# Group-norm square sum of the SSD branch moved from a plain fp32 matmul to split f32r matmuls, with the buffers, constants and semaphores it needs

A Trainium2 kernel in raw Bass, reviewed for correctness before it was run.

## The reference

~~~python
import math
import jax, jax.numpy as jnp
from jax import lax
import numpy as np
D_MODEL = 2048
BATCH = 1
SEQ = 256
DEPTH = 1
ATTN_HEADS = 16
ATTN_HEAD_DIM = 128
ATTN_W = ATTN_HEADS * ATTN_HEAD_DIM
SSM_HEADS = 32
SSM_HEAD_DIM = 64
SSM_W = SSM_HEADS * SSM_HEAD_DIM
MIX_W = ATTN_W + SSM_W
SSM_GROUPS = 8
SSM_HEADS_PER_GROUP = SSM_HEADS // SSM_GROUPS
SSM_STATE = 128
CONV_WIDTH = 5
CONV_DIM = SSM_W + 2 * SSM_GROUPS * SSM_STATE
CHUNK = 128
IN_W = 3 * ATTN_W + SSM_W + CONV_DIM + 2 * SSM_HEADS
DILATED_PATTERNS = ((128, 1), (512, 4), (2048, 16))
BLK = 64
NUM_BUCKETS = 32
MAX_DISTANCE = 1024
NEG_INF = -1e30
D_FF = 4 * D_MODEL
EPS = 1e-6
kernel_name = "hybrid_dilated_attn_ssd_block"
def rms_norm(x, g):
    xf = x.astype(jnp.float32)
    y = xf * lax.rsqrt(jnp.mean(xf * xf, axis=-1, keepdims=True) + EPS)
    return (y * g.astype(jnp.float32)).astype(x.dtype)
def t5_bucket(rel):
    nb = NUM_BUCKETS // 2
    max_exact = nb // 2
    ret = (rel > 0).astype(jnp.int32) * nb
    n = jnp.abs(rel)
    nf = jnp.maximum(n, 1).astype(jnp.float32)
    large = max_exact + (jnp.log(nf / max_exact) / math.log(MAX_DISTANCE / max_exact)
                         * (nb - max_exact)).astype(jnp.int32)
    large = jnp.minimum(large, nb - 1)
    return ret + jnp.where(n < max_exact, n, large)
def dilated_window_attention(q, k, v, rel_bias, window, dilation):
    b, S, H, e = q.shape
    half = window // (2 * dilation)
    L = S // dilation
    nb = -(-L // BLK)
    Lp = nb * BLK
    def to_sub(t):
        t = t.reshape(b, L, dilation, H, e).transpose(0, 2, 3, 1, 4)
        return jnp.pad(t, ((0, 0), (0, 0), (0, 0), (0, Lp - L), (0, 0)))
    def windows(t):
        tp = jnp.pad(to_sub(t), ((0, 0), (0, 0), (0, 0), (BLK, BLK), (0, 0)))
        tp = tp.reshape(b, dilation, H, nb + 2, BLK, e)
        return jnp.concatenate([tp[:, :, :, :-2], tp[:, :, :, 1:-1], tp[:, :, :, 2:]], axis=-2)
    qs = to_sub(q).reshape(b, dilation, H, nb, BLK, e)
    kw, vw = windows(k), windows(v)
    s_idx = jnp.arange(BLK)[:, None]
    t_idx = jnp.arange(3 * BLK)[None, :]
    rel = t_idx - BLK - s_idx
    bias = rel_bias[t5_bucket(rel * dilation)].transpose(2, 0, 1)
    key_pos = jnp.arange(nb)[:, None] * BLK + t_idx - BLK
    valid = (jnp.abs(rel) <= half)[None] & ((key_pos >= 0) & (key_pos < L))[:, None, :]
    scale = 1.0 / math.sqrt(e)
    logits = jnp.einsum('bdhnqe,bdhnke->bdhnqk', qs, kw).astype(jnp.float32) * scale
    logits = logits + bias[:, None].astype(jnp.float32)
    logits = jnp.where(valid, logits, NEG_INF)
    m = jnp.max(logits, axis=-1, keepdims=True)
    p = jnp.exp(logits - m)
    den = jnp.sum(p, axis=-1)
    o = jnp.einsum('bdhnqk,bdhnke->bdhnqe', p, vw.astype(jnp.float32)) / den[..., None]
    lse = m[..., 0] + jnp.log(den)
    o = o.reshape(b, dilation, H, Lp, e)[:, :, :, :L].transpose(0, 3, 1, 2, 4).reshape(b, S, H, e)
    lse = lse.reshape(b, dilation, H, Lp)[:, :, :, :L].transpose(0, 3, 1, 2).reshape(b, S, H)
    return o, lse
def segsum(a):
    T = a.shape[-1]
    cs = jnp.cumsum(a, axis=-1)
    diff = cs[..., :, None] - cs[..., None, :]
    return jnp.where(jnp.tril(jnp.ones((T, T), dtype=bool)), diff, -jnp.inf)
def ssd_chunked(x, dt, A, Bm, Cm):
    b, L, g, h, p = x.shape
    n = Bm.shape[-1]
    nc = L // CHUNK
    xc = (x.astype(jnp.float32) * dt[..., None]).reshape(b, nc, CHUNK, g, h, p)
    Bc = Bm.reshape(b, nc, CHUNK, g, n)
    Cc = Cm.reshape(b, nc, CHUNK, g, n)
    ac = (dt * A).reshape(b, nc, CHUNK, g, h).transpose(0, 3, 4, 1, 2)
    a_cum = jnp.cumsum(ac, axis=-1)
    Lmat = jnp.exp(segsum(ac))
    cb = jnp.einsum('bclgn,bcsgn->bgcls', Cc, Bc)
    y_diag = jnp.einsum('bgcls,bghcls,bcsghp->bclghp', cb, Lmat, xc)
    decay_states = jnp.exp(a_cum[..., -1:] - a_cum)
    states = jnp.einsum('bclgn,bghcl,bclghp->bcghpn', Bc, decay_states, xc)
    states = jnp.concatenate([jnp.zeros_like(states[:, :1]), states], axis=1)
    a_last = jnp.pad(a_cum[..., -1], ((0, 0), (0, 0), (0, 0), (1, 0)))
    chunk_decay = jnp.exp(segsum(a_last))
    states = jnp.einsum('bghzc,bcghpn->bzghpn', chunk_decay, states)[:, :-1]
    y_off = jnp.einsum('bclgn,bcghpn,bghcl->bclghp', Cc, states, jnp.exp(a_cum))
    return (y_diag + y_off).reshape(b, L, g, h, p).astype(x.dtype)
def ssd_mixer(z, xbc, dt_raw, conv_w, conv_b, dt_bias, a_log, d_skip, norm_g):
    b, S, _ = xbc.shape
    pad = CONV_WIDTH // 2
    xbc = lax.conv_general_dilated(xbc, conv_w[:, None, :], window_strides=(1,),
                                   padding=[(pad, pad)], dimension_numbers=('NWC', 'WIO', 'NWC'),
                                   feature_group_count=CONV_DIM) + conv_b
    xbc = jax.nn.silu(xbc)
    gn = SSM_GROUPS * SSM_STATE
    xs = xbc[..., :SSM_W].reshape(b, S, SSM_GROUPS, SSM_HEADS_PER_GROUP, SSM_HEAD_DIM)
    Bm = xbc[..., SSM_W:SSM_W + gn].reshape(b, S, SSM_GROUPS, SSM_STATE)
    Cm = xbc[..., SSM_W + gn:].reshape(b, S, SSM_GROUPS, SSM_STATE)
    dt = jax.nn.softplus(dt_raw.astype(jnp.float32).reshape(b, S, 2, SSM_GROUPS, SSM_HEADS_PER_GROUP)
                         + dt_bias.astype(jnp.float32).reshape(2, SSM_GROUPS, SSM_HEADS_PER_GROUP))
    A = -jnp.exp(a_log.astype(jnp.float32)).reshape(2, SSM_GROUPS, SSM_HEADS_PER_GROUP)
    flip = lambda t: t[:, ::-1]
    y_fwd = ssd_chunked(xs, dt[:, :, 0], A[0], Bm, Cm)
    y_bwd = flip(ssd_chunked(flip(xs), flip(dt[:, :, 1]), A[1], flip(Bm), flip(Cm)))
    y = y_fwd + y_bwd + xs * d_skip.reshape(SSM_GROUPS, SSM_HEADS_PER_GROUP)[..., None]
    y = y.reshape(b, S, SSM_W) * jax.nn.silu(z)
    y = rms_norm(y.reshape(b, S, SSM_GROUPS, SSM_W // SSM_GROUPS),
                 norm_g.reshape(SSM_GROUPS, SSM_W // SSM_GROUPS))
    return y.reshape(b, S, SSM_W)
def setup_inputs(seed: int = 0) -> dict:
    key = jax.random.key(seed)
    ks = jax.random.split(key, 20)
    f32 = jnp.float32
    nrm = lambda k, shape, s: jax.random.normal(k, shape, f32) * s
    dt0 = jnp.exp(jax.random.uniform(ks[8], (DEPTH, 2, SSM_HEADS), f32,
                                     math.log(1e-3), math.log(1e-1)))
    return {
        "x": nrm(ks[0], (BATCH, SEQ, D_MODEL), 1.0),
        "norm_mix_g": 1.0 + nrm(ks[1], (DEPTH, D_MODEL), 0.02),
        "w_in": nrm(ks[2], (DEPTH, D_MODEL, IN_W), D_MODEL ** -0.5),
        "q_norm_g": 1.0 + nrm(ks[3], (DEPTH, ATTN_HEAD_DIM), 0.02),
        "k_norm_g": 1.0 + nrm(ks[4], (DEPTH, ATTN_HEAD_DIM), 0.02),
        "rel_bias": nrm(ks[5], (NUM_BUCKETS, ATTN_HEADS), 0.5),
        "conv_w": nrm(ks[6], (DEPTH, CONV_WIDTH, CONV_DIM), CONV_WIDTH ** -0.5),
        "conv_b": nrm(ks[7], (DEPTH, CONV_DIM), 0.01),
        "dt_bias": dt0 + jnp.log(-jnp.expm1(-dt0)),
        "a_log": jnp.log(jax.random.uniform(ks[9], (DEPTH, 2, SSM_HEADS), f32, 1.0, 16.0)),
        "d_skip": 1.0 + nrm(ks[10], (DEPTH, SSM_HEADS), 0.1),
        "ssd_norm_g": 1.0 + nrm(ks[11], (DEPTH, SSM_W), 0.02),
        "w_out": nrm(ks[12], (DEPTH, MIX_W, D_MODEL), MIX_W ** -0.5),
        "norm_mlp_g": 1.0 + nrm(ks[13], (DEPTH, D_MODEL), 0.02),
        "w_up": nrm(ks[14], (DEPTH, D_MODEL, D_FF), D_MODEL ** -0.5),
        "w_down": nrm(ks[15], (DEPTH, D_FF, D_MODEL), D_FF ** -0.5),
    }
def reference(x, norm_mix_g, w_in, q_norm_g, k_norm_g, rel_bias, conv_w, conv_b, dt_bias,
              a_log, d_skip, ssd_norm_g, w_out, norm_mlp_g, w_up, w_down):
    b, S, _ = x.shape
    splits = np.cumsum([ATTN_W, ATTN_W, ATTN_W, SSM_W, CONV_DIM]).tolist()
    for layer in range(DEPTH):
        h = rms_norm(x, norm_mix_g[layer])
        u = h @ w_in[layer]
        q, k, v, z, xbc, dt_raw = jnp.split(u, splits, axis=-1)
        heads = lambda t: t.reshape(b, S, ATTN_HEADS, ATTN_HEAD_DIM)
        q = rms_norm(heads(q), q_norm_g[layer])
        k = rms_norm(heads(k), k_norm_g[layer])
        v = heads(v)
        outs, lses = [], []
        for window, dilation in DILATED_PATTERNS:
            o, lse = dilated_window_attention(q, k, v, rel_bias, window, dilation)
            outs.append(o)
            lses.append(lse)
        wts = jax.nn.softmax(jnp.stack(lses, axis=0), axis=0)
        attn = jnp.sum(wts[..., None] * jnp.stack(outs, axis=0), axis=0)
        attn = attn.astype(x.dtype).reshape(b, S, ATTN_W)
        ssd = ssd_mixer(z, xbc, dt_raw, conv_w[layer], conv_b[layer], dt_bias[layer],
                        a_log[layer], d_skip[layer], ssd_norm_g[layer])
        x = x + jnp.concatenate([attn, ssd], axis=-1) @ w_out[layer]
        hm = rms_norm(x, norm_mlp_g[layer]) @ w_up[layer]
        x = x + jnp.square(jax.nn.relu(hm)) @ w_down[layer]
    return x
_drawn_inputs = setup_inputs
def setup_inputs(seed=0):
    import zlib
    import numpy as np
    out = dict(_drawn_inputs(seed))
    spreads = {}
    factors = {'norm_mix_g': 2.921,
     'q_norm_g': 8.0,
     'k_norm_g': 8.0,
     'conv_b': 5.512,
     'ssd_norm_g': 4.533,
     'norm_mlp_g': 3.404}
    for name, (base, spread) in spreads.items():
        noise = np.random.default_rng([zlib.crc32(name.encode()), seed]).standard_normal(out[name].shape)
        drawn = base * np.exp(spread * noise) if base else spread * noise
        out[name] = __import__('jax').numpy.asarray(drawn.astype(out[name].dtype))
    for name, factor in factors.items():
        out[name] = (out[name] * factor).astype(out[name].dtype)
    return out
~~~

## The kernel before

This version passed the check below.

Parts that the change does not touch are left out, as marked.

~~~python
import math
from contextlib import ExitStack
import numpy as np
import concourse.bass as bass
from concourse import mybir
P = 128
SEQ, D_MODEL, D_FF = 256, 2048, 8192
HEADS, HEAD_DIM = 16, 128
SSM_HEADS, SSM_DIM, GROUPS = 32, 64, 8
PER_GROUP = SSM_HEADS // GROUPS
CONV_DIM = 4096
TAPS = 5
IN_W = 12352
BUCKETS = 32
EPS = 1e-6
PATTERNS = ((128, 1), (512, 4), (2048, 16))
TT = SEQ // P
UNIT = 512
KT = 16
CH = 8
KC = KT // CH
RING = 4
X_SPLIT = 1280
DVE_CHUNKS = (3, 7)
POOL_CHUNKS = tuple(j for j in range(CH) if j not in DVE_CHUNKS)
WIN = 3 * CH
LEAD = 3
COL_Q, COL_K, COL_V, COL_Z, COL_X = 0, 2048, 4096, 6144, 8192
COL_B, COL_C, COL_DT = 10240, 11264, 12288
GROUP_SLOT = (0, 12)
CONV_SLOTS = {0: (0, 1), 1: (2,), 6: (3,), 7: (4,)}
ROW = 384
# ... lines 33 to 47 left out
def build(nc, x, norm_mix_g, w_in, q_norm_g, k_norm_g, rel_bias, conv_w, conv_b, dt_bias, a_log,
          d_skip, ssd_norm_g, w_out, norm_mlp_g, w_up, w_down, bias_table, out):
    f32, f32r = mybir.dt.float32, mybir.dt.float32r
    ALU, ACT, AX = mybir.AluOpType, mybir.ActivationFunctionType, mybir.AxisListType
# ... lines 52 to 59 left out
    rel_rows = nc.dram_tensor("rel_rows", [HEADS, 512], f32).ap()
    rel_tiles = nc.dram_tensor("rel_tiles", [P, HEADS, ROW], f32).ap()
    decay_rows = nc.dram_tensor("decay_rows", [64, SEQ], f32).ap()
    with ctx:
        words = (nc.sbuf_usable_end - nc.sbuf_base - 64) // 32 * 8
        ctx.enter_context(nc.sbuf_tensor("arena", [P, words], f32))
# ... lines 66 to 70 left out
            if at is None:
                top[0] += (size + 31) // 32 * 32
                assert top[0] <= end, (name, top[0], end)
            return nc.alloc_sbuf_tensor_at(name, shape, dt, offset=offset)
        act_base = top[0]
        actT_hi = place("actT_hi", [P, KT, SEQ], f32r)
        actT_lo = place("actT_lo", [P, KT, SEQ], f32r)
        xres = place("xres", [P, 4, TT, UNIT], f32, at=act_base)
        cat_base = top[0]
        cat_hi = place("cat_hi", [P, 2 * KT, SEQ], f32r)
        cat_lo = place("cat_lo", [P, 2 * KT, SEQ], f32r)
        hid_hi = place("hid_hi", [P, KT, SEQ], f32r, at=cat_base)
        hid_lo = place("hid_lo", [P, KT, SEQ], f32r, at=cat_base + KT * SEQ * 4)
        raw = [place(f"raw{j}", [P, KC, UNIT]) for j in range(CH)]
        w_hi = [place(f"w_hi{j}", [P, KC, UNIT], f32r) for j in range(RING)]
        w_lo = [place(f"w_lo{j}", [P, KC, UNIT], f32r) for j in range(RING)]
        ident = place("ident", [P, P])
        ones = place("ones", [P, P])
        parA = place("parA", [P, P])
        parB = place("parB", [P, 114])
        gqk = place("gqk", [P, 1])
        small = place("small", [P, 48])
        halfneg = place("halfneg", [P, 8])
        dskip = place("dskip", [P, 16])
        dskip_all = place("dskip_all", [P, SSM_HEADS])
        tokp = place("tokp", [P, 5, 64])
        phase = top[0]
        x_in = place("x_in", [P, TT, D_MODEL], at=cat_base)
        junk = place("junk", [P, D_MODEL], at=cat_base + 16384)
        rowsA = place("rowsA", [P, P], at=cat_base + 24576)
        rowsB = place("rowsB", [114, P], at=cat_base + 25088)
        relw = place("relw", [BUCKETS + 1, HEADS], at=cat_base + 25600)
        reltab = place("reltab", [BUCKETS + 1, 512], at=cat_base + 25664)
        relout = place("relout", [HEADS, 512], at=cat_base + 27712)
        junk2 = place("junk2", [P, D_MODEL], at=phase + 16384)
        rs_row = place("rs_row", [P, SEQ], at=phase + 24576)
        rs_diag = place("rs_diag", [P, TT, P], at=phase + 25600)
        xg = [place(f"xg{i}", [P, KC, SEQ], at=phase + 2048 * i) for i in range(2)]
        ssd = [cat_base, cat_base + 16384, cat_base + 32768, cat_base + 32768 + 16384]
        def at_of(cursor, size):
            offset = cursor[0]
            cursor[0] += size
            return offset
        lo1 = [cat_base + 32768]
        dt_raw = place("dt_raw", [P, KT, 64], at=at_of(lo1, 4096))
        dt_hi = place("dt_hi", [P, KT, 64], f32r, at=at_of(lo1, 4096))
        dt_lo = place("dt_lo", [P, KT, 64], f32r, at=at_of(lo1, 4096))
        lo2 = [cat_base + 32768]
        gate_t = place("gate_t", [P, 2, SEQ], at=at_of(lo2, 2048))
        gate = place("gate", [P, 2, SEQ], at=at_of(lo2, 2048))
        gate_sq = place("gate_sq", [P, 2, SEQ], at=at_of(lo2, 2048))
        xtok = place("xtok", [P, TT, SEQ], at=at_of(lo2, 2048))
        mean_sq = place("mean_sq", [P, SEQ], at=at_of(lo2, 1024))
        log_ms = place("log_ms", [P, SEQ], at=at_of(lo2, 1024))
        rnorm = place("rnorm", [P, SEQ], at=at_of(lo2, 1024))
        newton = place("newton", [P, SEQ], at=at_of(lo2, 1024))
        gate_n = gate_t
        hi1 = [phase + 4096]
        mask = place("mask", [P, 6, P], at=at_of(hi1, 3072))
        cbm = place("cbm", [P, 6, P], at=at_of(hi1, 3072))
        mix = [place(f"mix{i}", [P, 6, P], at=at_of(hi1, 3072)) for i in range(PER_GROUP)]
        decay = place("decay", [P, 2, PER_GROUP, SEQ], at=at_of(hi1, 8192))
        zs = place("zs", [P, 4, SEQ], at=at_of(hi1, 4096))
        conv_in = place("conv_in", [P, 2, 4, SEQ + 4], at=at_of(hi1, 8320))
        assert hi1[0] <= end, (hi1[0], end)
        lo3 = [cat_base]
        conv = place("conv", [P, 4, SEQ], at=at_of(lo3, 4096))
        conv_t = place("conv_t", [P, 4, SEQ], at=at_of(lo3, 4096))
        xbc = place("xbc", [P, 4, SEQ], at=at_of(lo3, 4096))
        lo4 = [cat_base + 32768 + 16384]
        dtv = {n: place("dt_" + n, [64, SEQ], at=at_of(lo4, 1024))
               for n in ("v", "e", "r", "z", "z2", "p", "soft", "a")}
        prefix = place("prefix", [64, TT, P + 1], at=at_of(lo4, 1088))
        dt_rows = place("dt_rows", [64, 5, P], at=at_of(lo4, 2560))
        dtcol = place("dtcol", [64, 8], at=at_of(lo4, 64))
        one_row = place("one_row", [64, P], at=at_of(lo4, 512))
        qk_n = [place(n, [P, TT, UNIT], at=cat_base + 32768 * i + 12288) for i, n in enumerate(("q_n", "k_n"))]
        att = [phase]
        sq_tmp = place("sq_tmp", [P, TT, UNIT], at=at_of(att, 4096))
        v_hi, v_lo = (place(n, [P, TT, UNIT], f32r, at=at_of(att, 4096)) for n in ("v_hi", "v_lo"))
        qkT_hi, qkT_lo = (place(n, [P, 4, 2, SEQ], f32r, at=at_of(att, 8192)) for n in ("qkT_hi", "qkT_lo"))
        bias_t = [place(f"bias_t{i}", [P, ROW], at=at_of(att, 4 * ROW)) for i in range(2)]
        prob = [place(f"prob{i}", [P, TT, SEQ], at=at_of(att, 2048)) for i in range(2)]
        pT_hi, pT_lo = (place(n, [P, TT, SEQ], f32r, at=at_of(att, 2048)) for n in ("pT_hi", "pT_lo"))
# ... lines 155 to 158 left out
        acc = place("acc", [P, 4, TT, UNIT], at=at_of(mlp, 16384))
        sq_junk = place("sq_junk", [P, UNIT], at=at_of(mlp, 2048))
        relu_t = place("relu_t", [P, 4, SEQ], at=at_of(mlp, 4096))
        relu_sq = place("relu_sq", [P, 4, SEQ], at=at_of(mlp, 4096))
        ssum = place("ssum", [P, TT, 4], at=at_of(mlp, 32))
        inv_ms = place("inv_ms", [P, 3, TT], at=at_of(mlp, 32))
        assert mlp[0] <= end
        psum = ctx.enter_context(nc.psum_tensor("psum", [P, 8, UNIT], f32))
        M0, M1 = psum[:, 6, :], psum[:, 7, :]
        def bank_pair(n):
            return psum[:, 2 * n:2 * n + 2, :]
        def tiles(n):
            return bank_pair(n).rearrange("p b (t s) -> p (b t) s", t=2)
        def sem(name):
            return ctx.enter_context(nc.semaphore(name))
        raw_in = [sem(f"raw_in{j}") for j in range(CH)]
        hi_ready, lo_pool, lo_dve, chunk_used = sem("hi_ready"), sem("lo_pool"), sem("lo_dve"), sem("chunk_used")
        x_in_s = [sem(f"x_in{t}") for t in range(TT)]
        table_in = sem("table_in")
        rows_in, relw_in, col_in, dtw_in, dskip_in = (sem(n) for n in (
            "rows_in", "relw_in", "col_in", "dtw_in", "dskip_in"))
        consts, pool_masks = sem("consts"), sem("pool_masks")
        x_sq, x_sq_dve, x_ms, x_rs, rs_diagonal, rs_spread, rs_row_in = (sem(n) for n in (
            "x_sq", "x_sq_dve", "x_ms", "x_rs", "rs_diagonal", "rs_spread", "rs_row_in"))
        params_t, params_ready, rel_done, rel_copied, rel_stored = (sem(n) for n in (
            "params_t", "params_ready", "rel_done", "rel_copied", "rel_stored"))
        xt_done, xg_ready, xh_ready, xl_ready = (sem(n) for n in ("xt_done", "xg_ready", "xh_ready", "xl_ready"))
        dt_hi_ready, dt_lo_ready, dt_done, dt_act, dt_step, dt_tok, decay_stored = (sem(n) for n in (
            "dt_hi_ready", "dt_lo_ready", "dt_done", "dt_act", "dt_step", "dt_tok", "decay_stored"))
        m0_free, m1_free = sem("m0_free"), sem("m1_free")
        xbc_in, conv_step, conv_tanh, xbc_ready = (sem(n) for n in (
            "xbc_in", "conv_step", "conv_tanh", "xbc_ready"))
        decay_in = sem("decay_in")
        args_ready, decays_ready, scaled, mix_ready, y_done = (sem(n) for n in (
            "args_ready", "decays_ready", "scaled", "mix_ready", "y_done"))
        x_transposed, xtok_ready, cb_done, cb_masked = (sem(n) for n in (
            "x_transposed", "xtok_ready", "cb_done", "cb_masked"))
        gated, gate_squared, norm_summed, ln_ready, rn_ready, newton_step, normed, ssd_hi, ssd_lo = (sem(n) for n in (
            "gated", "gate_squared", "norm_summed", "ln_ready", "rn_ready", "newton_step", "normed", "ssd_hi", "ssd_lo"))
        z_tanh, z_ready = sem("z_tanh"), sem("z_ready")
        qk_sq, qk_ss, qk_ms, qk_rs, qk_normed, v_high, v_low = (sem(n) for n in (
            "qk_sq", "qk_ss", "qk_ms", "qk_rs", "qk_normed", "v_high", "v_low"))
        bias_in = [sem(f"bias_in{i}") for i in range(2)]
        qk_transposed, qkT_ready, scores, logits, neg_max, probs, recip, p_normed = (sem(n) for n in (
            "qk_transposed", "qkT_ready", "scores", "logits", "neg_max", "probs", "recip", "p_normed"))
        qkT_high, pT_high = sem("qkT_high"), sem("pT_high")
        p_transposed, pT_ready, pv_done, att_hi, att_lo = (sem(n) for n in (
            "p_transposed", "pT_ready", "pv_done", "att_hi", "att_lo"))
        xres_in, added, squared_mid, mid_step = sem("xres_in"), sem("added"), sem("squared_mid"), sem("mid_step")
        relu_done, relu_squared, hid_hi_s, hid_lo_s, down_added, out_stored = (sem(n) for n in (
            "relu_done", "relu_squared", "hid_hi_s", "hid_lo_s", "down_added", "out_stored"))
        block = ctx.enter_context(nc.Block())
# ... lines 211 to 217 left out
        MIX_UNITS = 24
        OUT_U = MIX_UNITS
        MLP_U = OUT_U + 8
# ... lines 221 to 319 left out
        def _(pool):
            pool.memset(ident[:, :], 1.0).then_inc(consts, 1)
            pool.memset(ones[:, :], 1.0).then_inc(consts, 1)
            pool.memset(halfneg[:, :], -0.5).then_inc(consts, 1)
            pool.memset(relw[:, :], 1.0).then_inc(consts, 1)
            pool.memset(one_row[:, :], 1.0).then_inc(consts, 1)
            pool.memset(prefix[:, :, 0:1], 0.0).then_inc(consts, 1)
            pool.memset(conv_in[:, :, :, 0:2], 0.0).then_inc(consts, 1)
            pool.memset(conv_in[:, :, :, SEQ + 2:SEQ + 4], 0.0).then_inc(consts, 1)
            pool.memset(dtcol[:, 3:4], 1.0).then_inc(consts, 1)
            pool.memset(mask[:, :, :], 1.0).then_inc(consts, 1)
            pool.wait_ge(consts, 10)
            pool.memset(dtcol[0:32, 3:4], -1.0).then_inc(consts, 1)
            pool.wait_ge(consts, 11)
            pool.affine_select(out=ident[:, :], in_=ident[:, :], compare_op=ALU.is_equal, fill=0.0, base=0,
                               pattern=[[-1, P]], channel_multiplier=1).then_inc(pool_masks, 1)
# ... lines 336 to 343 left out
            def low(U, j):
                i = j % RING
                pool.wait_ge(hi_ready, CH * U + j + 1)
                pool.tensor_tensor(w_lo[i][:, :, :], raw[j][:, :, :], w_hi[i][:, :, :].bitcast(f32),
                                   ALU.subtract).then_inc(lo_pool, 1)
            def unit(U):
                for j in POOL_CHUNKS:
# ... lines 351 to 359 left out
                    if s == 11 + LEAD:
                        qk_root(2 * a)
                    if s == 19 + LEAD:
                        qk_root(2 * a + 1)
            for U in range(3):
                unit(U)
            with pool.Fori(3, 12) as U:
                unit(U)
            att_window(0)
            with pool.Fori(1, 4) as a:
                att_window(a)
            with pool.Fori(OUT_U, MLP_U + 32) as U:
                unit(U)
        @block.scalar
        def _(act):
            act.dma_start(x_in[:, 1, :].rearrange("p (n c) -> p n c", c=UNIT), x_v[:, 1]).then_inc(x_in_s[1], 16)
            act.wait_ge(consts, 2)
            act.activation(junk[:, 0:1], ones[:, 0:1], ACT.Square).then_inc(table_in, 1)
            act.dma_start(reltab[:, :], bias_table).then_inc(relw_in, 16)
            act.wait_ge(consts, 4)
            act.dma_start(relw[0:BUCKETS, :], rel_bias).then_inc(relw_in, 16)
            act.wait_ge(table_in, 1)
            act.wait_ge(x_in_s[0], 16)
            act.activation(junk[:, :], x_in[:, 0, :], ACT.Square, accum_out=small[:, 0:1]).then_inc(x_sq, 1)
            act.wait_ge(x_in_s[1], 16)
            act.wait_ge(x_sq, 1)
            act.activation(junk[:, X_SPLIT:], x_in[:, 1, X_SPLIT:], ACT.Square, accum_out=small[:, 44:45]).then_inc(x_sq, 1)
            def x_high(R):
                r = R % 8
                act.wait_ge(xg_ready, R + 1)
                act.activation(actT_hi[:, KC * r:KC * r + KC, :], xg[R % 2][:, :, :], ACT.Copy).then_inc(xh_ready, 1)
            def high(U, j):
                act.wait_ge(raw_in[j], 48 * (U + 1))
                if positive(CH * U + j - RING + 1):
                    act.wait_ge(chunk_used, CH * U + j - RING + 1)
                act.activation(w_hi[j % RING][:, :, :], raw[j][:, :, :], ACT.Copy).then_inc(hi_ready, 1)
            def high_ahead(U0, s):
                n, j = divmod(s + LEAD, CH)
                high(U0 + n, j)
            def xbc_copy(G, i):
                act.wait_ge(chunk_used, 24 * G_pair(G, i) + CH * (i + 1))
                if not isinstance(G, int) or G > 1:
                    act.wait_ge(conv_step, 20 * (G - 1))
                act.wait_ge(consts, 8)
                act.activation(conv_in[:, i, :, 2:2 + SEQ], tiles(i), ACT.Copy).then_inc(xbc_in, 1)
            def G_pair(G, i):
                return (G - i) // 2 if isinstance(G, int) else pair_of[0]
# ... lines 407 to 412 left out
                act.wait_ge(args_ready, H + 1)
                act.activation(mix[h][:, :, :], mix[h][:, :, :], ACT.Exp).then_inc(decays_ready, 1)
            def conv_tanh_of(G):
                act.wait_ge(conv_step, 20 * (G + 1))
                act.activation(conv_t[:, :, :], conv[:, :, :], ACT.Tanh).then_inc(conv_tanh, 1)
            def ssd_slot(s, m, more=True):
                for i, o in enumerate(GROUP_SLOT):
                    G, k = 2 * m + i, s - o
                    if k in (0, 1):
                        for h in (2 * k, 2 * k + 1):
                            head_exp(4 * G + h, h)
                    if k == 2:
                        act.wait_ge(x_transposed, G + 1)
                        act.activation(xtok[:, :, :], M0.rearrange("p (t s) -> p t s", t=2), ACT.Copy)\
                            .then_inc(xtok_ready, 1)
                    if k == 8:
                        act.wait_ge(gated, G + 2)
                        act.activation(gate_sq[:, :, :], gate[:, :, :], ACT.Square).then_inc(gate_squared, 1)
                    if k == 8 and (i == 0 or more):
                        conv_tanh_of(G + 1)
                    if k == 10:
                        act.wait_ge(m1_free, G + 2)
                        act.activation(log_ms[:, :], mean_sq[:, :], ACT.Ln).then_inc(ln_ready, 1)
                        act.wait_ge(ln_ready, G + 1)
                        act.activation(rnorm[:, :], log_ms[:, :], ACT.Exp, scale=-0.5).then_inc(rn_ready, 1)
                    if k == 11:
                        act.wait_ge(normed, G + 1)
                        for c in range(2):
                            ins = act.activation(cat_hi[:, ds(KT + 2 * G + c, 1), :], gate_n[:, c:c + 1, :], ACT.Copy,
                                                 scale=parB[:, ds(96 + 2 * G + c, 1)])
                        ins.then_inc(ssd_hi, 1)
            def qk_square(n, a):
                i = n_parity[0]
                act.wait_ge(chunk_used, 24 * (4 + a) + CH * (i + 1))
                if positive(n):
                    act.wait_ge(qk_ss, n)
                act.activation(sq_tmp[:, :, :], bank_pair(i), ACT.Square).then_inc(qk_sq, 1)
            n_parity = [0]
            def v_copy(a):
                act.wait_ge(chunk_used, 24 * (5 + a))
                act.wait_ge(att_lo, 4 * a + 1)
                act.activation(v_hi[:, :, :], bank_pair(2), ACT.Copy).then_inc(v_high, 1)
            def att_slot(s, g):
                for h in range(4):
                    H = 4 * g + h
                    if s == h + 1:
                        act.wait_ge(qk_transposed, H + 1)
                        act.activation(qkT_hi[:, h, 0, :], (M0, M1)[h % 2][:, 0:SEQ], ACT.Copy, scale=gqk[:, 0:1])
                        act.activation(qkT_hi[:, h, 1, :], (M0, M1)[h % 2][:, SEQ:2 * SEQ], ACT.Copy)\
                            .then_inc(qkT_high, 1)
                    if s == 6 + 4 * h:
# ... lines 464 to 472 left out
                    if s == 10 + 4 * h:
                        act.wait_ge(pv_done, H + 1)
                        act.activation(cat_hi[:, ds(H, 1), :], M1[:, 0:SEQ].rearrange("p (o s) -> p o s", o=1),
                                       ACT.Copy).then_inc(att_hi, 1)
            high(0, 0)
            act.wait_ge(rs_spread, 1)
            act.activation(rs_row[:, :], bank_pair(2)[:, 0, 0:SEQ], ACT.Copy).then_inc(rs_row_in, 1)
            high(0, 1)
            for R in range(8):
# ... lines 482 to 486 left out
            act.wait_ge(dtw_in, 16)
            act.activation(dt_hi[:, :, :], dt_raw[:, :, :], ACT.Copy).then_inc(dt_hi_ready, 1)
            act.wait_ge(col_in, 32)
            act.activation(dtcol[:, 2:3], dtcol[:, 1:2], ACT.Exp).then_inc(dt_act, 1)
# ... lines 491 to 579 left out
            def hid_high(n, q):
                act.wait_ge(relu_squared, 4 * q + n + 1)
                act.activation(hid_hi[:, 4 * n:4 * n + 4, :], relu_sq[:, :, :], ACT.Copy).then_inc(hid_hi_s, 1)
            def mlp_quarter(q, start):
                for s in range(start, 8 * CH):
# ... lines 585 to 594 left out
        def _(dve):
# ... lines 596 to 604 left out
            dve.wait_ge(x_sq, 2)
            tt_(small[:, 1:2], small[:, 1:2], small[:, 44:45], ALU.add).then_inc(x_sq_dve, 1)
            dve.wait_ge(x_sq_dve, 2)
            ts_(small[:, 2:4], small[:, 0:2], 1.0 / D_MODEL, EPS, ALU.mult, ALU.add).then_inc(x_ms, 1)
# ... lines 609 to 636 left out
            def x_low(R):
                r = R % 8
                dve.wait_ge(xh_ready, R + 1)
                tt_(actT_lo[:, KC * r:KC * r + KC, :], xg[R % 2][:, :, :],
                    actT_hi[:, KC * r:KC * r + KC, :].bitcast(f32), ALU.subtract).then_inc(xl_ready, 1)
            def low(U, j):
                i = j % RING
                dve.wait_ge(hi_ready, CH * U + j + 1)
                tt_(w_lo[i][:, :, :], raw[j][:, :, :], w_hi[i][:, :, :].bitcast(f32), ALU.subtract).then_inc(lo_dve, 1)
            def low_ahead(U0, s):
                n, j = divmod(s + LEAD, CH)
# ... lines 648 to 658 left out
            def mix_head(G, h):
# ... lines 660 to 666 left out
                dve.wait_ge(scaled, H + 1)
                tt_(w[:, 0:6:5, :], w[:, 0:3:2, :], w[:, 3:6:2, :], ALU.add).then_inc(mix_ready, 1)
            def convolve(G, i, taps):
                dve.wait_ge(xbc_in, G + 1)
# ... lines 671 to 692 left out
            def gate_group(G, i):
# ... lines 694 to 699 left out
                dve.wait_ge(z_ready, pair_of[0] + 1)
                tt_(gate[:, :, :], gate_t[:, :, :], zs[:, 2 * i:2 * i + 2, :], ALU.mult).then_inc(gated, 1)
            pair_of = [None]
            def group_mean(G):
                dve.wait_ge(norm_summed, G + 1)
                ts_(mean_sq[:, :], M1[:, 0:SEQ], 1.0 / (4 * 256), EPS, ALU.mult, ALU.add).then_inc(m1_free, 1)
            def group_norm(G):
                dve.wait_ge(rn_ready, G + 1)
                stt_(newton[:, :], rnorm[:, :], -0.5, rnorm[:, :], ALU.mult, ALU.mult).then_inc(newton_step, 1)
                dve.wait_ge(newton_step, 3 * G + 1)
                dve.wait_ge(m1_free, G + 2)
                tt_(newton[:, :], newton[:, :], mean_sq[:, :], ALU.mult).then_inc(newton_step, 1)
                dve.wait_ge(newton_step, 3 * G + 2)
                stt_(rnorm[:, :], newton[:, :], 1.5, rnorm[:, :], ALU.add, ALU.mult).then_inc(newton_step, 1)
                dve.wait_ge(newton_step, 3 * G + 3)
                rb = rnorm[:, :].rearrange("p (o s) -> p o s", o=1).broadcast_to([P, 2, SEQ])
                tt_(gate_n[:, :, :], gate[:, :, :], rb, ALU.mult).then_inc(normed, 1)
            def group_low(G):
                dve.wait_ge(normed, G + 1)
                dve.wait_ge(ssd_hi, G + 1)
                for c in range(2):
                    k = ds(KT + 2 * G + c, 1)
                    ins = stt_(cat_lo[:, k, :], gate_n[:, c:c + 1, :], parB[:, ds(96 + 2 * G + c, 1)],
                               cat_hi[:, k, :].bitcast(f32), ALU.mult, ALU.subtract)
                ins.then_inc(ssd_lo, 1)
            def z_silu(m):
                dve.wait_ge(z_tanh, m + 1)
                stt_(zs[:, :, :], zs[:, :, :], 1.0, tiles(2), ALU.add, ALU.mult).then_inc(z_ready, 1)
            def next_group(G, k):
                if k == 9:
                    silu(G)
                if 8 <= k < 12:
                    decay_args(G, k - 8)
            def ssd_slot(s, m, more=True):
                pair_of[0] = m
                for i, o in enumerate(GROUP_SLOT):
                    G, k = 2 * m + i, s - o
                    if k == 2:
                        mask_cb(G)
                    if 2 <= k < 6:
                        mix_head(G, k - 2)
                    if k == 8:
                        gate_group(G, i)
                    if k == 9:
                        group_mean(G)
                    if k == 10:
                        group_norm(G)
                    if k == 11:
                        group_low(G)
                    if k in CONV_SLOTS and (i == 0 or more):
                        convolve(G + 1, 1 - i, CONV_SLOTS[k])
                    if i == 0 or more:
                        next_group(G + 1, k)
                if s == 2:
                    z_silu(m)
            def qk_sum(n):
                dve.wait_ge(qk_sq, n + 1)
                sq = sq_tmp[:, :, :].rearrange("p t (h e) -> p (t h) e", e=HEAD_DIM)
                dve.tensor_reduce(qk_s[:, 0, :], sq, axis=AX.X, op=ALU.add).then_inc(qk_ss, 1)
                dve.wait_ge(qk_ss, n + 1)
                ts_(qk_s[:, 1, :], qk_s[:, 0, :], 1.0 / HEAD_DIM, EPS, ALU.mult, ALU.add).then_inc(qk_ms, 1)
            def qk_norm(n, i, a):
# ... lines 762 to 764 left out
                rs = qk_s[:, 2, :].rearrange("p (h o) -> p h o", o=1).broadcast_to([P, 8, HEAD_DIM])
                tt_(qk_n[i][:, :, :].rearrange("p t (h e) -> p (t h) e", e=HEAD_DIM),
                    bank_pair(i).rearrange("p t (h e) -> p (t h) e", e=HEAD_DIM), rs, ALU.mult).then_inc(qk_normed, 1)
            def att_slot(s, g):
                if s == 2:
                    dve.wait_ge(v_high, g + 1)
                    tt_(v_lo[:, :, :], bank_pair(2), v_hi[:, :, :].bitcast(f32), ALU.subtract).then_inc(v_low, 1)
                for h in range(4):
                    H = 4 * g + h
                    i = h % 2
                    if s == h + 1:
                        dve.wait_ge(qkT_high, H + 1)
                        stt_(qkT_lo[:, h, 0, :], (M0, M1)[i][:, 0:SEQ], gqk[:, 0:1],
                             qkT_hi[:, h, 0, :].bitcast(f32), ALU.mult, ALU.subtract)
                        tt_(qkT_lo[:, h, 1, :], (M0, M1)[i][:, SEQ:2 * SEQ], qkT_hi[:, h, 1, :].bitcast(f32),
                            ALU.subtract).then_inc(qkT_ready, 1)
                    if s == 5 + 4 * h:
                        dve.wait_ge(scores, H + 1)
# ... lines 783 to 799 left out
                    if s == 8 + 4 * h:
                        dve.wait_ge(pT_high, H + 1)
                        tt_(pT_lo[:, :, :], M1.rearrange("p (t s) -> p t s", t=2), pT_hi[:, :, :].bitcast(f32),
                            ALU.subtract).then_inc(pT_ready, 1)
                    if s == 10 + 4 * h:
                        dve.wait_ge(att_hi, H + 1)
                        tt_(cat_lo[:, ds(H, 1), :], M1[:, 0:SEQ].rearrange("p (o s) -> p o s", o=1),
                            cat_hi[:, ds(H, 1), :].bitcast(f32), ALU.subtract).then_inc(att_lo, 1)
            dve.wait_ge(rs_row_in, 1)
            dve.wait_ge(params_ready, 2)
# ... lines 810 to 827 left out
            dve.wait_ge(rel_done, 1)
            dve.tensor_copy(relout[:, :], M1[0:HEADS, :]).then_inc(rel_copied, 1)
            dve.wait_ge(dt_hi_ready, 1)
            tt_(dt_lo[:, :, :], dt_raw[:, :, :], dt_hi[:, :, :].bitcast(f32), ALU.subtract).then_inc(dt_lo_ready, 1)
            dve.wait_ge(dt_act, 1)
            ts_(dtcol[:, 4:5], dtcol[:, 2:3], dtcol[:, 3:4], None, ALU.mult).then_inc(dt_step, 1)
# ... lines 834 to 856 left out
            def dt_sums():
# ... lines 858 to 860 left out
                F, B = slice(0, 32), slice(32, 64)
# ... lines 862 to 867 left out
            def dt_tokens():
                dve.wait_ge(dt_tok, 1)
                dve.tensor_copy(tokp[:, :, :].rearrange("p a h -> p (a h)"), M1[:, 0:320]).then_inc(m1_free, 1)
            for s in range(CH - LEAD, WIN):
                low_ahead(0, s)
# ... lines 873 to 907 left out
            def out_add(n):
                dve.wait_ge(chunk_used, CH * (OUT_U + n + 1))
                dve.wait_ge(xres_in, 32)
                if n < 4:
                    tt_(xres[:, n], bank_pair((0, 1, 2, 0)[n]), xres[:, n], ALU.add).then_inc(added, 1)
                else:
                    tt_(acc[:, n - 4], bank_pair((1, 2, 0, 1)[n - 4]), xres[:, n - 4], ALU.add).then_inc(added, 1)
            def mid_block(b):
                for R in (8 + 2 * b, 9 + 2 * b):
# ... lines 917 to 938 left out
            def relu_square(n, q):
# ... lines 940 to 942 left out
                if positive(4 * q + n):
                    dve.wait_ge(hid_lo_s, 4 * q + n)
                tt_(relu_sq[:, :, :], relu_t[:, :, :], relu_t[:, :, :], ALU.mult).then_inc(relu_squared, 1)
            def hid_low(n, q):
                dve.wait_ge(hid_hi_s, 4 * q + n + 1)
                tt_(hid_lo[:, 4 * n:4 * n + 4, :], relu_sq[:, :, :], hid_hi[:, 4 * n:4 * n + 4, :].bitcast(f32),
                    ALU.subtract).then_inc(hid_lo_s, 1)
            def down_add(U, n, q):
                dve.wait_ge(chunk_used, CH * (U + 1))
# ... lines 952 to 973 left out
        def _(pe):
            def mm(o, lhsT, rhs, first, last, **kw):
                return pe.matmul(o, lhsT, rhs, start=first, stop=last, **kw)
            pe.sem_inc(y_done, PER_GROUP)
            def chunk_by_weights(U, j, pair, skip=False):
                wait_low(pe, U, j)
                i = j % RING
# ... lines 981 to 1013 left out
            def ssd_slot(s, m):
                for i, o in enumerate(GROUP_SLOT):
                    G, k = 2 * m + i, s - o
                    if k == 1:
# ... lines 1018 to 1021 left out
                                ins = pe.transpose(M0[:, SEQ * t + P * c:SEQ * t + P * c + P],
                                                   xbc[:, c, P * t:P * t + P], ident[:, :])
                        ins.then_inc(x_transposed, 1)
                        pe.wait_ge(m1_free, G + 1)
                        for t in range(TT):
                            ins = mm(M1[:, SEQ * t:SEQ * (t + 1)], xbc[:, 2, P * t:P * t + P], xbc[:, 3, :], True, True)
                        ins.then_inc(cb_done, 1)
                    if k in (5, 7):
                        pe.wait_ge(xtok_ready, G + 1)
                        pe.wait_ge(mix_ready, 4 * G + k - 3)
                        for t in range(TT):
                            for h in (k - 5, k - 4):
                                ins = mm(M0[64 * (h % 2):64 * (h % 2) + 64, SEQ * (h // 2):SEQ * (h // 2 + 1)],
                                         xtok[:, t, 64 * h:64 * h + 64], mix[h][:, 4 * t:4 * t + 2, :],
                                         t == 0, t == TT - 1)
                                if t == TT - 1:
                                    ins.then_inc(y_done, 1)
                    if k == 9:
                        pe.wait_ge(gate_squared, G + 1)
                        pe.wait_ge(cb_masked, G + 1)
                        for c in range(2):
                            ins = mm(M1[:, 0:SEQ], ones[:, :], gate_sq[:, c, :], c == 0, c == 1)
                        ins.then_inc(norm_summed, 1)
            def att_slot(s, g):
                for h in range(4):
                    H = 4 * g + h
                    if s == h:
                        pe.wait_ge(qk_normed, 2 * g + 2)
                        if h == 0:
                            pe.wait_ge(m0_free, 9)
                            pe.wait_ge(logits, 4 * g + 2)
                        if h == 1:
                            pe.wait_ge(m1_free, 9)
                            pe.wait_ge(att_lo, 4 * g + 1)
                        if h > 1:
                            pe.wait_ge(qkT_ready, H - 1)
                        for n in range(2):
                            for t in range(TT):
                                ins = pe.transpose((M0, M1)[h % 2][:, SEQ * n + P * t:SEQ * n + P * t + P],
                                                   qk_n[n][:, t, P * h:P * h + P], ident[:, :])
                        ins.then_inc(qk_transposed, 1)
                    if s == 4 + 4 * h:
# ... lines 1064 to 1066 left out
                        for t in range(TT):
                            for n, (q, k) in enumerate(((qkT_lo, qkT_hi), (qkT_hi, qkT_lo), (qkT_hi, qkT_hi))):
                                ins = mm(M0[:, SEQ * t:SEQ * (t + 1)], q[:, h, 0, P * t:P * t + P], k[:, h, 1, :],
                                         n == 0, n == 2)
                        ins.then_inc(scores, 1)
# ... lines 1072 to 1090 left out
            pe.wait_ge(pool_masks, 1)
            pe.wait_ge(consts, 11)
            pe.wait_ge(rows_in, 128)
            pe.transpose(M0[:, 0:P], rowsA[:, :], ident[:, :])
            pe.transpose(M0[:, P:P + 114], rowsB[:, :], ident[0:114, 0:114]).then_inc(params_t, 1)
            pe.wait_ge(params_ready, 2)
            for R in range(3):
# ... lines 1098 to 1101 left out
                if R == 0:
                    pe.wait_ge(consts, 2)
                    pe.wait_ge(rs_diagonal, 2)
                    for t in range(TT):
# ... lines 1106 to 1114 left out
            for s in range(WIN):
# ... lines 1116 to 1121 left out
                if s == 5:
                    pe.wait_ge(relw_in, 32)
                    pe.wait_ge(xg_ready, 8)
                    mm(M1[0:HEADS, :], relw[:, :], reltab[:, :], True, True).then_inc(rel_done, 1)
                if s == 6:
                    dt_unit()
# ... lines 1128 to 1214 left out
DT_STEPS = 21
_INS = ["x", "norm_mix_g", "w_in", "q_norm_g", "k_norm_g", "rel_bias", "conv_w", "conv_b", "dt_bias", "a_log",
        "d_skip", "ssd_norm_g", "w_out", "norm_mlp_g", "w_up", "w_down"]
def kernel(**inputs):
# ... lines 1219 to 1222 left out
    for name in _INS:
        a = np.ascontiguousarray(inputs[name])
        arrays[f"in_{name}"] = a
        args.append(nc.dram_tensor(f"in_{name}", a.shape, mybir.dt.from_np(a.dtype), kind="ExternalInput").ap())
    table = bias_constants()
    arrays["bias_table"] = table
    args.append(nc.dram_tensor("bias_table", table.shape, mybir.dt.float32, kind="ExternalInput").ap())
    out = nc.dram_tensor("out", (1, SEQ, D_MODEL), mybir.dt.float32, kind="ExternalOutput").ap()
# ... lines 1231 to 1234 left out
~~~

## The change

The sum of squares for each SSD group's RMS norm was one fp32 matmul of `ones` against `gate_sq` per channel tile. The change splits `gate_sq` into a rounded f32r part `sq_hi` and a remainder `sq_lo`, and multiplies both by an f32r matrix of ones, accumulating in the same PSUM columns. The scalar engine makes the high part and `ones_r`, and the vector engine makes the low part. The two new tiles take the start of the free attention half of `cat_hi`, and the convolution buffers move up behind them.

~~~diff
--- before.py
+++ after.py
@@ -85,8 +85,9 @@
         w_hi = [place(f"w_hi{j}", [P, KC, UNIT], f32r) for j in range(RING)]
         w_lo = [place(f"w_lo{j}", [P, KC, UNIT], f32r) for j in range(RING)]
         ident = place("ident", [P, P])
         ones = place("ones", [P, P])
+        ones_r = place("ones_r", [P, P], f32r)
         parA = place("parA", [P, P])
         parB = place("parB", [P, 114])
         gqk = place("gqk", [P, 1])
         small = place("small", [P, 48])
@@ -115,16 +116,18 @@
         dt_raw = place("dt_raw", [P, KT, 64], at=at_of(lo1, 4096))
         dt_hi = place("dt_hi", [P, KT, 64], f32r, at=at_of(lo1, 4096))
         dt_lo = place("dt_lo", [P, KT, 64], f32r, at=at_of(lo1, 4096))
         lo2 = [cat_base + 32768]
+        lo3 = [cat_base]
         gate_t = place("gate_t", [P, 2, SEQ], at=at_of(lo2, 2048))
         gate = place("gate", [P, 2, SEQ], at=at_of(lo2, 2048))
         gate_sq = place("gate_sq", [P, 2, SEQ], at=at_of(lo2, 2048))
         xtok = place("xtok", [P, TT, SEQ], at=at_of(lo2, 2048))
         mean_sq = place("mean_sq", [P, SEQ], at=at_of(lo2, 1024))
         log_ms = place("log_ms", [P, SEQ], at=at_of(lo2, 1024))
         rnorm = place("rnorm", [P, SEQ], at=at_of(lo2, 1024))
         newton = place("newton", [P, SEQ], at=at_of(lo2, 1024))
+        sq_hi, sq_lo = (place(n, [P, 2, SEQ], f32r, at=at_of(lo3, 2048)) for n in ("sq_hi", "sq_lo"))
         gate_n = gate_t
         hi1 = [phase + 4096]
         mask = place("mask", [P, 6, P], at=at_of(hi1, 3072))
         cbm = place("cbm", [P, 6, P], at=at_of(hi1, 3072))
@@ -132,9 +135,8 @@
         decay = place("decay", [P, 2, PER_GROUP, SEQ], at=at_of(hi1, 8192))
         zs = place("zs", [P, 4, SEQ], at=at_of(hi1, 4096))
         conv_in = place("conv_in", [P, 2, 4, SEQ + 4], at=at_of(hi1, 8320))
         assert hi1[0] <= end, (hi1[0], end)
-        lo3 = [cat_base]
         conv = place("conv", [P, 4, SEQ], at=at_of(lo3, 4096))
         conv_t = place("conv_t", [P, 4, SEQ], at=at_of(lo3, 4096))
         xbc = place("xbc", [P, 4, SEQ], at=at_of(lo3, 4096))
         lo4 = [cat_base + 32768 + 16384]
@@ -173,9 +175,9 @@
             return ctx.enter_context(nc.semaphore(name))
         raw_in = [sem(f"raw_in{j}") for j in range(CH)]
         hi_ready, lo_pool, lo_dve, chunk_used = sem("hi_ready"), sem("lo_pool"), sem("lo_dve"), sem("chunk_used")
         x_in_s = [sem(f"x_in{t}") for t in range(TT)]
-        table_in = sem("table_in")
+        table_in, sq_high, sq_low = sem("table_in"), sem("sq_high"), sem("sq_low")
         rows_in, relw_in, col_in, dtw_in, dskip_in = (sem(n) for n in (
             "rows_in", "relw_in", "col_in", "dtw_in", "dskip_in"))
         consts, pool_masks = sem("consts"), sem("pool_masks")
         x_sq, x_sq_dve, x_ms, x_rs, rs_diagonal, rs_spread, rs_row_in = (sem(n) for n in (
@@ -374,8 +376,9 @@
         def _(act):
             act.dma_start(x_in[:, 1, :].rearrange("p (n c) -> p n c", c=UNIT), x_v[:, 1]).then_inc(x_in_s[1], 16)
             act.wait_ge(consts, 2)
             act.activation(junk[:, 0:1], ones[:, 0:1], ACT.Square).then_inc(table_in, 1)
+            act.activation(ones_r[:, :], ones[:, :], ACT.Copy).then_inc(consts, 1)
             act.dma_start(reltab[:, :], bias_table).then_inc(relw_in, 16)
             act.wait_ge(consts, 4)
             act.dma_start(relw[0:BUCKETS, :], rel_bias).then_inc(relw_in, 16)
             act.wait_ge(table_in, 1)
@@ -427,8 +430,10 @@
                             .then_inc(xtok_ready, 1)
                     if k == 8:
                         act.wait_ge(gated, G + 2)
                         act.activation(gate_sq[:, :, :], gate[:, :, :], ACT.Square).then_inc(gate_squared, 1)
+                        act.wait_ge(gate_squared, G + 1)
+                        act.activation(sq_hi[:, :, :], gate_sq[:, :, :], ACT.Copy).then_inc(sq_high, 1)
                     if k == 8 and (i == 0 or more):
                         conv_tanh_of(G + 1)
                     if k == 10:
                         act.wait_ge(m1_free, G + 2)
@@ -739,8 +744,12 @@
                     if 2 <= k < 6:
                         mix_head(G, k - 2)
                     if k == 8:
                         gate_group(G, i)
+                    if k == 8:
+                        dve.wait_ge(sq_high, G + 1)
+                        tt_(sq_lo[:, :, :], gate_sq[:, :, :], sq_hi[:, :, :].bitcast(f32), ALU.subtract)\
+                            .then_inc(sq_low, 1)
                     if k == 9:
                         group_mean(G)
                     if k == 10:
                         group_norm(G)
@@ -1036,12 +1045,14 @@
                                          t == 0, t == TT - 1)
                                 if t == TT - 1:
                                     ins.then_inc(y_done, 1)
                     if k == 9:
-                        pe.wait_ge(gate_squared, G + 1)
+                        pe.wait_ge(sq_low, G + 1)
+                        pe.wait_ge(consts, 12)
                         pe.wait_ge(cb_masked, G + 1)
                         for c in range(2):
-                            ins = mm(M1[:, 0:SEQ], ones[:, :], gate_sq[:, c, :], c == 0, c == 1)
+                            mm(M1[:, 0:SEQ], ones_r[:, :], sq_lo[:, c, :], c == 0, False)
+                            ins = mm(M1[:, 0:SEQ], ones_r[:, :], sq_hi[:, c, :], False, c == 1)
                         ins.then_inc(norm_summed, 1)
             def att_slot(s, g):
                 for h in range(4):
                     H = 4 * g + h
~~~

## The check

The check is the build for the chip, then a run in the instruction-level simulator with its race detector on. The run must end, and the outputs must be finite and agree with the reference within bounds. The ways it can end:

A. it passes
B. a data race: two accesses to the same memory (SBUF, PSUM or DRAM) that nothing orders, a PSUM bank conflict among them
C. a semaphore race: a wait that different increments can meet, or an increment or clear that is not ordered with a wait and can change what the wait sees
D. deadlock or hang: instructions wait on each other for ever, whether the build finds the cycle, the simulator stops, or the run times out
E. NaN or inf turns up in an output or on the way
F. wrong values: finite, but they differ from the reference by more than the check allows
G. a read of memory that was never written or still holds another tile's data, or an access out of bounds
H. the build refuses the kernel: no space, an operand or instruction that the hardware rules do not allow, or a check of the builder such as low-precision accumulation
I. the chip stops the program with an error

## The review, before the run

**Semaphore `consts` (least trusted).** Before the change only Pool raised it. Ten memsets each add 1, `pool.wait_ge(consts, 10)` follows, an eleventh memset of `dtcol` adds 1, and `pool.wait_ge(consts, 11)` follows. A value n therefore meant "the first n Pool memsets are done".

The scalar engine now adds `act.activation(ones_r[:, :], ones[:, :], ACT.Copy).then_inc(consts, 1)`. That increment is ordered only after Pool's second memset, by `act.wait_ge(consts, 2)`. It may land anywhere among Pool's increments 3 to 11.

Partial waits then become ambiguous:
- `act.wait_ge(consts, 4)` guards the DMA into `relw` against Pool's fourth memset, `pool.memset(relw[:, :], 1.0)`. Four can now be Pool's four, or Pool's three plus the scalar engine's own one. In the second case the memset may land over the loaded `rel_bias`.
- `pool.wait_ge(consts, 10)` and `pool.wait_ge(consts, 11)` can each be met one memset early.
- The `act.wait_ge(consts, 8)` in `xbc_copy` may have the same ambiguity.

Only the new `pe.wait_ge(consts, 12)` names the full total. Elsewhere the kernel keeps producers apart (`lo_pool`/`lo_dve`, `x_sq`/`x_sq_dve`). Friendly timing, with Pool finishing first, does not create an ordering. This happens in the first instructions of the program.

**Moved convolution buffers.** `sq_hi` and `sq_lo` take 4096 bytes from `lo3`. `conv` is now at `cat_base+4096`, `conv_t` at +8192 and `xbc` at +12288..16384. `q_n` sits at exactly `cat_base+12288` with 4096 bytes, so `xbc` and `q_n` now alias; before, `xbc` ended where `q_n` starts.

Pair 3 runs its SSD slots in window 4, where q of attention window 0 is also projected. `silu(7)` fills `xbc` at slot 9, and PE reads it at slot 13 (k == 1 of G = 7). Q is complete after slot 7, and Pool's root is at `s == 11 + LEAD`, which is about slot 11. The DVE write of `q_n` therefore probably falls while `xbc` is live. The exact slot is in lines not shown. This is a second serious suspect, a data race or wrong values, but far later in the run.

**`sq_hi` reuse.** The scalar engine rewrites it for the next group after `gated`. DVE raises `gated` after `group_mean(G)`, which waits `norm_summed`, so PE has finished reading. Safe.

**`sq_lo` and `gate_sq` reuse.** DVE writes `sq_lo` after the same `norm_summed` wait. Its read of `gate_sq` precedes the next `gate_group` on DVE, which gates the next Square. Safe.

**RAW on the new tiles.** The scalar engine waits `gate_squared, G + 1` before its copy. DVE waits `sq_high, G + 1` and PE waits `sq_low, G + 1`. `sq_low` follows `sq_high`, so one wait covers both. Each counter rises once per group over eight groups. Safe.

**`sq_hi`/`sq_lo` against other tenants.** They overlap `x_in` at the start and `cat_hi` slots 0 to 3 later. The first write of those `cat_hi` slots waits `pv_done`, which is behind PE's last norm matmul. Safe.

**PSUM.** The four matmuls into `M1[:, 0:SEQ]` have one start (`c == 0` on the low part) and one stop (`c == 1` on the high part). `cb_masked` still guards the bank. Safe.

**Deadlock.** At slot 8 DVE raises `gated` before it waits `sq_high`. The scalar engine needs only `gated` and its own square before raising it, and its convolution wait comes after. No cycle.

**Space.** `ones_r` adds 512 bytes. By the visible placements, the end of `hi1` goes from about 210720 to 211232 bytes. The page "SBUF — State Buffer" of the Trainium skill gives about 208 KiB usable (212992 bytes), so it should fit.

**Dtypes and numerics.** Both matmul operands are f32r and the split keeps the remainder. The result should be as close as the other split products.

A 2%, B 23%, C 63%, D 1%, E 1%, F 7%, G 1%, H 2%, I 0%.

Forecast: C

## The result

The version failed with a semaphore race.

~~~text
SemaphoreRace: Pool (I-1857) waits for semaphore $122 consts >= 10, which can be met by Pool (I-1846) (incremented it to 1), Pool (I-1847) (incremented it to 2), Pool (I-1848) (incremented it to 3), Pool (I-1849) (incremented it to 4), Pool (I-1850) (incremented it to 5), Pool (I-1851) (incremented it to 6), Pool (I-1852) (incremented it to 7), Pool (I-1853) (incremented it to 8), Pool (I-1854) (incremented it to 9), Pool (I-1855) (incremented it to 10) and also by Pool (I-1846) (incremented it to 1), Pool (I-1847) (incremented it to 2), Pool (I-1848) (incremented it to 3), Pool (I-1849) (incremented it to 4), Pool (I-1850) (incremented it to 5), Pool (I-1851) (incremented it to 6), Pool (I-1852) (incremented it to 7), Pool (I-1853) (incremented it to 8), Pool (I-1854) (incremented it to 9), Activation (I-2116) (incremented it to 11): on hardware the wait may pass after either.
~~~

## The repair

A later version passed the same check. Against the failing version:

~~~diff
--- before.py
+++ after.py
@@ -120,19 +120,20 @@
         lo3 = [cat_base]
         gate_t = place("gate_t", [P, 2, SEQ], at=at_of(lo2, 2048))
         gate = place("gate", [P, 2, SEQ], at=at_of(lo2, 2048))
         gate_sq = place("gate_sq", [P, 2, SEQ], at=at_of(lo2, 2048))
         xtok = place("xtok", [P, TT, SEQ], at=at_of(lo2, 2048))
         mean_sq = place("mean_sq", [P, SEQ], at=at_of(lo2, 1024))
         log_ms = place("log_ms", [P, SEQ], at=at_of(lo2, 1024))
         rnorm = place("rnorm", [P, SEQ], at=at_of(lo2, 1024))
         newton = place("newton", [P, SEQ], at=at_of(lo2, 1024))
-        sq_hi, sq_lo = (place(n, [P, 2, SEQ], f32r, at=at_of(lo3, 2048)) for n in ("sq_hi", "sq_lo"))
+        sq_hi = place("sq_hi", [P, 2, SEQ], f32r, at=cat_base + 32768)
+        sq_lo = place("sq_lo", [P, 2, SEQ], f32r, at=lo2[0] - 3072)
         gate_n = gate_t
         hi1 = [phase + 4096]
         mask = place("mask", [P, 6, P], at=at_of(hi1, 3072))
         cbm = place("cbm", [P, 6, P], at=at_of(hi1, 3072))
         mix = [place(f"mix{i}", [P, 6, P], at=at_of(hi1, 3072)) for i in range(PER_GROUP)]
         decay = place("decay", [P, 2, PER_GROUP, SEQ], at=at_of(hi1, 8192))
         zs = place("zs", [P, 4, SEQ], at=at_of(hi1, 4096))
         conv_in = place("conv_in", [P, 2, 4, SEQ + 4], at=at_of(hi1, 8320))
         assert hi1[0] <= end, (hi1[0], end)
@@ -170,19 +171,19 @@
         def bank_pair(n):
             return psum[:, 2 * n:2 * n + 2, :]
         def tiles(n):
             return bank_pair(n).rearrange("p b (t s) -> p (b t) s", t=2)
         def sem(name):
             return ctx.enter_context(nc.semaphore(name))
         raw_in = [sem(f"raw_in{j}") for j in range(CH)]
         hi_ready, lo_pool, lo_dve, chunk_used = sem("hi_ready"), sem("lo_pool"), sem("lo_dve"), sem("chunk_used")
         x_in_s = [sem(f"x_in{t}") for t in range(TT)]
-        table_in, sq_high, sq_low = sem("table_in"), sem("sq_high"), sem("sq_low")
+        table_in, ones_rounded, sq_high, sq_low = (sem(n) for n in ("table_in", "ones_rounded", "sq_high", "sq_low"))
         rows_in, relw_in, col_in, dtw_in, dskip_in = (sem(n) for n in (
             "rows_in", "relw_in", "col_in", "dtw_in", "dskip_in"))
         consts, pool_masks = sem("consts"), sem("pool_masks")
         x_sq, x_sq_dve, x_ms, x_rs, rs_diagonal, rs_spread, rs_row_in = (sem(n) for n in (
             "x_sq", "x_sq_dve", "x_ms", "x_rs", "rs_diagonal", "rs_spread", "rs_row_in"))
         params_t, params_ready, rel_done, rel_copied, rel_stored = (sem(n) for n in (
             "params_t", "params_ready", "rel_done", "rel_copied", "rel_stored"))
         xt_done, xg_ready, xh_ready, xl_ready = (sem(n) for n in ("xt_done", "xg_ready", "xh_ready", "xl_ready"))
         dt_hi_ready, dt_lo_ready, dt_done, dt_act, dt_step, dt_tok, decay_stored = (sem(n) for n in (
@@ -371,19 +372,19 @@
             with pool.Fori(1, 4) as a:
                 att_window(a)
             with pool.Fori(OUT_U, MLP_U + 32) as U:
                 unit(U)
         @block.scalar
         def _(act):
             act.dma_start(x_in[:, 1, :].rearrange("p (n c) -> p n c", c=UNIT), x_v[:, 1]).then_inc(x_in_s[1], 16)
             act.wait_ge(consts, 2)
             act.activation(junk[:, 0:1], ones[:, 0:1], ACT.Square).then_inc(table_in, 1)
-            act.activation(ones_r[:, :], ones[:, :], ACT.Copy).then_inc(consts, 1)
+            act.activation(ones_r[:, :], ones[:, :], ACT.Copy).then_inc(ones_rounded, 1)
             act.dma_start(reltab[:, :], bias_table).then_inc(relw_in, 16)
             act.wait_ge(consts, 4)
             act.dma_start(relw[0:BUCKETS, :], rel_bias).then_inc(relw_in, 16)
             act.wait_ge(table_in, 1)
             act.wait_ge(x_in_s[0], 16)
             act.activation(junk[:, :], x_in[:, 0, :], ACT.Square, accum_out=small[:, 0:1]).then_inc(x_sq, 1)
             act.wait_ge(x_in_s[1], 16)
             act.wait_ge(x_sq, 1)
             act.activation(junk[:, X_SPLIT:], x_in[:, 1, X_SPLIT:], ACT.Square, accum_out=small[:, 44:45]).then_inc(x_sq, 1)
@@ -1041,19 +1042,19 @@
                         for t in range(TT):
                             for h in (k - 5, k - 4):
                                 ins = mm(M0[64 * (h % 2):64 * (h % 2) + 64, SEQ * (h // 2):SEQ * (h // 2 + 1)],
                                          xtok[:, t, 64 * h:64 * h + 64], mix[h][:, 4 * t:4 * t + 2, :],
                                          t == 0, t == TT - 1)
                                 if t == TT - 1:
                                     ins.then_inc(y_done, 1)
                     if k == 9:
                         pe.wait_ge(sq_low, G + 1)
-                        pe.wait_ge(consts, 12)
+                        pe.wait_ge(ones_rounded, 1)
                         pe.wait_ge(cb_masked, G + 1)
                         for c in range(2):
                             mm(M1[:, 0:SEQ], ones_r[:, :], sq_lo[:, c, :], c == 0, False)
                             ins = mm(M1[:, 0:SEQ], ones_r[:, :], sq_hi[:, c, :], False, c == 1)
                         ins.then_inc(norm_summed, 1)
             def att_slot(s, g):
                 for h in range(4):
                     H = 4 * g + h
                     if s == h:
~~~

## Which parts matter

Each of these was run through the same check:

- only the part of the repair at lines 129 to 129 (from `sq_hi, sq_lo = (place(n, [P, 2, SEQ], f32r, at=at_of(lo3, 2048)) for n`) of the failing version: failed with a semaphore race, as before
- only the part of the repair at lines 179 to 179 (from `table_in, sq_high, sq_low = sem("table_in"), sem("sq_high"), sem("sq_l`) of the failing version: failed with a semaphore race, as before
- the repair without its part at lines 129 to 129 (from `sq_hi, sq_lo = (place(n, [P, 2, SEQ], f32r, at=at_of(lo3, 2048)) for n`) of the failing version: failed with a data race ("RaceCondition: Single-core race (core 0) / WRITE(q_n_132) without proper synchronization with prior op READ(xbc_119) which is PE instruction #2689, but this WRITE is only synchronized with PE instructions through #2664. / Prior Instruction I-7767 :  PE Matmult wait:S[m0_free]>=8 out=[dt.float32@psum_set+3072:[[4096, 128], [1, 128]]] in=[dt.float32@ident_72_set:[[128, 128], [1, 128]], dt.float32@xbc_119_set:[[1024, 128], [1, 128]]] start_tensor_calc=True stop_tensor_calc=True is_transpose=True tile_size=(128, 128) tile_position=(0, 0) ")
- the repair without its part at lines 380 to 380 (from `act.activation(ones_r[:, :], ones[:, :], ACT.Copy).then_inc(consts, 1)`) of the failing version: failed with a semaphore race, as before
- the repair without its part at lines 1050 to 1050 (from `pe.wait_ge(consts, 12)`) of the failing version: deadlocked ("DeadlockException: Deadlock detected! / simulate(): machine quiescent with 11 timeline(s) still parked — deadlock: /   core 0 I-12206: parked on SemWait { wait: SyncWait { sync_type: semaphore, id: 109, ant_name: Some("lo_pool"), wait_mode: sem_ge_reg, wait_value: None, wait_reg: Some("SP_tmp_639") }, receive_overhead_ns: 0 }")

## Why

**The fault.** One line added a second, unordered producer to a counter whose partial values were in use: `act.activation(ones_r[:, :], ones[:, :], ACT.Copy).then_inc(consts, 1)`.

Before the change, only Pool raised `consts` in the code shown. Ten memsets each add 1, then come `pool.wait_ge(consts, 10)`, an eleventh increment and `pool.wait_ge(consts, 11)`. With one producer, a value n could only mean Pool's first n memsets.

The scalar engine's increment comes after `act.wait_ge(consts, 2)`, so it is ordered after Pool's first two memsets and before none of Pool's later increments of `consts`. Pool's wait for 10 can therefore be met by ten Pool increments, or by nine Pool increments plus the scalar engine's one. Those are the two sets in the message. In the simulated run `Activation (I-2116)` "incremented it to 11", so Pool's ten came first there. The checker objects because nothing enforces that order.

The same arithmetic makes `act.wait_ge(consts, 4)` and `pool.wait_ge(consts, 11)` ambiguous. `act.wait_ge(consts, 8)` in `xbc_copy` comes much later, behind a `chunk_used` wait, and the early increments may be settled by then. The message names only the wait for 10. `pe.wait_ge(consts, 12)` asks for the full total, eleven plus one, and is not ambiguous.

**What removes it.** The three edits at lines 179, 380 and 1050 work together. The first declares `ones_rounded`, the second raises it in place of `consts`, and the third makes PE wait on it. `consts` has one producer again, so this is a cure.
- Line 179 alone leaves the race, because it only declares the semaphore.
- The repair without line 380 still fails with the semaphore race.
- The repair without line 1050 deadlocks. `consts` then stops at Pool's 11 and PE waits for 12 at k == 9. The printed waiter, parked on `lo_pool`, fits a chain downstream of PE: `high` waits `chunk_used`, and Pool's `low` waits `hi_ready`. The waiter's own code and PE's `chunk_used` increments are not printed, so that chain is inferred.

**A second fault, hidden by the first.** Line 129 has nothing to do with the semaphore race; applying it alone leaves that race in place. The repair without it no longer stops on the semaphore race and fails with a data race between a write of `q_n` and a PE transpose reading `xbc`.

The arithmetic is as follows. `sq_hi` and `sq_lo` took 4096 bytes from `lo3`, which pushed `xbc` from `cat_base+8192` to `cat_base+12288`. `q_n` occupies 4096 bytes from `cat_base+12288`, so the two coincide exactly. The write is synchronized with PE only through #2664, while the reading transpose is #2689. Its output at `psum_set+3072` is 6 × 512, the start of `M0`. Its wait `m0_free>=8` suggests G = 7, but that wait line is not printed.

The repair puts `xbc` back at 8192..12288, ending where `q_n` starts. `sq_hi` now shares the bytes of `gate_t`, which DVE has consumed before `gated`. They are next written as `gate_n`, after `norm_summed`. `sq_lo` starts at `lo2[0] - 3072`, which covers `log_ms` and `rnorm`. Both are written only after `m1_free`, which DVE raises behind `norm_summed`.

**Not settled.** Which of the other `consts` waits the checker would also have refused is not run. Line 129 and the semaphore lines are both needed for the pass.

## On a chip

The race is real on a chip, though its harm depends on timing: if the scalar engine's increment arrives while Pool has counted three, `act.wait_ge(consts, 4)` passes early and the memset of `relw` to 1.0 can land over the loaded `rel_bias`. That rests on the code; no chip run is shown. The Pool wait in the message may do less harm, since the Trainium skill's "GPSIMD Engine Reference" gives each Pool core its own 16 partitions and places the danger in reads across cores.

## The review in hindsight

The forecast was right. The deciding step was reading a value n of `consts` as "the first n Pool memsets are done", then noting that the new increment "may land anywhere among Pool's increments 3 to 11". That led straight to the ambiguous `pool.wait_ge(consts, 10)` that the tool named. It also held that "Friendly timing, with Pool finishing first, does not create an ordering", and the message shows nearly that order: Pool's first ten increments came before the scalar engine's, which made 11.

The second suspect was correct as well. The review computed that `xbc` and `q_n` alias at `cat_base+12288`, and the run of the repair without line 129 reported that pair, with PE as the reader. The review rightly ranked it later in the run. Listing `act.wait_ge(consts, 8)` as ambiguous is doubtful, since it stands behind a `chunk_used` wait. On the second suspect the review could only say "probably" because the slot of the `q_n` write is in lines left out.

## What to carry to other kernels

When an increment is added to an existing semaphore, list every wait on it: a wait below the new total can become ambiguous where the new increment is not ordered against the other increments and that wait. A one-off event from another engine should get its own semaphore, and its producer and its wait must move together, since moving only the producer left a total that was never reached and a deadlock. When a buffer is carved from a shared cursor, recompute the address of everything placed behind it and compare with the fixed offsets nearby. A first reported fault may hide a second, so check both.
